# A change to a kernel

A Trainium2 kernel in Tile. Each change is traced through the code before it is run; then its result is given, and at the end why.

## The inputs

From the reference program:

~~~python
D_MODEL = 1024
BATCH = 1
SEQ = 1024
DEPTH = 2
N_A_LAYERS = DEPTH // 2
N_B_LAYERS = DEPTH - N_A_LAYERS
HG_HEADS = 8
HG_DIM = D_MODEL // HG_HEADS
HG_CHUNK = 32
SW_Q_HEADS = 16
SW_KV_HEADS = 4
SW_HEAD_DIM = D_MODEL // SW_Q_HEADS
SW_GROUP = SW_Q_HEADS // SW_KV_HEADS
SW_WINDOW = 128
REL_BUCKETS = 32
REL_MAX_DIST = 128
FFN_DIM = 2816
CONV_WIDTH = 3
ALPHA = (2.0 * DEPTH) ** 0.25
BETA = (8.0 * DEPTH) ** -0.25
LN_EPS = 1e-5
RMS_EPS = 1e-6
kernel_name = "yoco_hgrn2_swa_sink_convffn"
_drawn_inputs = setup_inputs
def setup_inputs(seed: int = 0) -> dict:
    key = jax.random.key(seed)
    ks = jax.random.split(key, 24)
    D, F = D_MODEL, FFN_DIM
    kv_dim = SW_KV_HEADS * SW_HEAD_DIM
    nrm = jax.random.normal
    x = nrm(ks[0], (BATCH, SEQ, D), jnp.float32)
    hgrn_w_in = nrm(ks[1], (N_A_LAYERS, D, 4 * D), jnp.float32) * D ** -0.5
    hgrn_w_in = hgrn_w_in.at[..., 2 * D:3 * D].multiply(BETA)
    hgrn_lb_logits = nrm(ks[2], (N_A_LAYERS + 1, D), jnp.float32) * 0.5
    hgrn_gnorm_w = 1.0 + 0.02 * nrm(ks[3], (N_A_LAYERS, HG_DIM), jnp.float32)
    hgrn_w_out = nrm(ks[4], (N_A_LAYERS, D, D), jnp.float32) * D ** -0.5 * BETA
    swa_w_q = nrm(ks[5], (N_B_LAYERS, D, D), jnp.float32) * D ** -0.5
    swa_sinks = nrm(ks[6], (N_B_LAYERS, SW_Q_HEADS), jnp.float32) * 0.5
    swa_w_out = nrm(ks[7], (N_B_LAYERS, D, D), jnp.float32) * D ** -0.5 * BETA
    shared_w_kv = nrm(ks[8], (D, 2 * kv_dim), jnp.float32) * D ** -0.5
    shared_w_kv = shared_w_kv.at[:, kv_dim:].multiply(BETA)
    rel_bias = nrm(ks[9], (REL_BUCKETS, SW_Q_HEADS), jnp.float32) * 0.5
    ffn_w_in = nrm(ks[10], (DEPTH, D, 2 * F), jnp.float32) * D ** -0.5 * BETA
    ffn_conv_w = nrm(ks[11], (DEPTH, CONV_WIDTH, 2 * F), jnp.float32) * CONV_WIDTH ** -0.5
    ffn_conv_b = nrm(ks[12], (DEPTH, 2 * F), jnp.float32) * 0.02
    ffn_w_out = nrm(ks[13], (DEPTH, F, D), jnp.float32) * F ** -0.5 * BETA
    ln_mix_g = 1.0 + 0.02 * nrm(ks[14], (DEPTH, D), jnp.float32)
    ln_mix_b = 0.02 * nrm(ks[15], (DEPTH, D), jnp.float32)
    ln_ffn_g = 1.0 + 0.02 * nrm(ks[16], (DEPTH, D), jnp.float32)
    ln_ffn_b = 0.02 * nrm(ks[17], (DEPTH, D), jnp.float32)
    return {"x": x, "hgrn_w_in": hgrn_w_in, "hgrn_lb_logits": hgrn_lb_logits,
            "hgrn_gnorm_w": hgrn_gnorm_w, "hgrn_w_out": hgrn_w_out,
            "swa_w_q": swa_w_q, "swa_sinks": swa_sinks, "swa_w_out": swa_w_out,
            "shared_w_kv": shared_w_kv, "rel_bias": rel_bias,
            "ffn_w_in": ffn_w_in, "ffn_conv_w": ffn_conv_w, "ffn_conv_b": ffn_conv_b,
            "ffn_w_out": ffn_w_out, "ln_mix_g": ln_mix_g, "ln_mix_b": ln_mix_b,
            "ln_ffn_g": ln_ffn_g, "ln_ffn_b": ln_ffn_b}
def setup_inputs(seed=0):
    import zlib
    import numpy as np
    out = dict(_drawn_inputs(seed))
    spreads = {}
    factors = {'hgrn_lb_logits': 4.483,
     'hgrn_gnorm_w': 25.717,
     'swa_sinks': 37.944,
     'rel_bias': 4.733,
     'ffn_conv_b': 8.0}
    for name, (base, spread) in spreads.items():
        noise = np.random.default_rng([zlib.crc32(name.encode()), seed]).standard_normal(out[name].shape)
        drawn = base * np.exp(spread * noise) if base else spread * noise
        out[name] = __import__('jax').numpy.asarray(drawn.astype(out[name].dtype))
    for name, factor in factors.items():
        out[name] = (out[name] * factor).astype(out[name].dtype)
    return out
~~~

## The kernel

This version passes the check below. Parts that the changes do not touch are left out, as marked.

~~~python
from contextlib import ExitStack, nullcontext
import numpy as np
import concourse.bass as bass
import concourse.tile as tile
from concourse import mybir
from concourse._compat import with_exitstack
from concourse.masks import make_identity
F32 = mybir.dt.float32
F32R = mybir.dt.float32r
U8 = mybir.dt.uint8
AF = mybir.ActivationFunctionType
ALU = mybir.AluOpType
P = 128
S = 1024
D = 1024
NB = S // P
KC = D // P
BL = 32
NH = 8
FF = 2816
NF = FF // P
ALPHA = float(4.0 ** 0.25)
LN_EPS = 1e-5
RMS_EPS = 1e-6
NEG = -3.0e38
BUCKETS = (list(range(16)) + [16] * 3 + [17] * 2 + [18] * 3 + [19] * 3 + [20] * 4 + [21] * 4
# ... lines 27 to 45 left out
class Order:
    def __init__(self):
        self.t = 0.0
        self.chains = []
    def spawn(self, gen, delay=0.0):
        task = [self.t + delay, gen]
        self.chains.append(task)
        return task
    def step(self, task):
        try:
            wait = next(task[1])
            task[0] = self.t + wait
        except StopIteration:
            task[1] = None
            self.chains.remove(task)
    def tick(self):
        for task in sorted(self.chains, key=lambda k: k[0]):
            if task[0] <= self.t:
                self.step(task)
    def finish(self, tasks):
        for task in tasks:
            while task[1] is not None:
                self.step(task)
@with_exitstack
def trunk(ctx: ExitStack, tc: tile.TileContext, a: dict, out: bass.AP):
    nc = tc.nc
    PS = bass.MemoryType.PSUM
    od = Order()
    EN = mybir.EngineType
    cp = ctx.enter_context(tc.tile_pool(name="cp", bufs=1))
    sm = ctx.enter_context(tc.tile_pool(name="sm", bufs=2))
    mmp = ctx.enter_context(tc.tile_pool(name="mmp", bufs=4, space=PS))
    axp = ctx.enter_context(tc.tile_pool(name="axp", bufs=2, space=PS))
    drp = ctx.enter_context(tc.tile_pool(name="drp", bufs=1, space=bass.MemoryType.DRAM))
    T = cp.tile([P, 2, KC, S], F32R, name="T")
    Y = cp.tile([P, 8, D], F32, name="Y")
    HL = cp.tile([P, 12, 1024], F32R, name="HL")
    ident = cp.tile([P, P], F32, name="ident")
    nhalf = cp.tile([P, 1], F32, name="nhalf")
    par = cp.tile([P, 81], F32, name="par")
    cwt = cp.tile([P, 2, 4, 2 * NF], F32, name="cwt")
    lbt = cp.tile([P, 2, NH], F32, name="lbt")
    msk = cp.tile([P, 7 * BL + P], U8, name="msk")
    h2d = drp.tile([P, 8, D], F32, name="h2d")
    ynd = drp.tile([P, 8, D], F32, name="ynd")
    gd = drp.tile([P, NF, S], F32, name="gd")
    rbd = drp.tile([16, P, 2 * P], F32, name="rbd")
    bsd = [drp.tile([P, FF // 256, 2, D], F32, name=f"bsd{l}") for l in range(2)]
    def psmm():
        return mmp.tile([P, 512], F32, name="psmm")
    def psax():
        return axp.tile([P, 1024], F32, name="psax")
    def urgent():
        return tc.high_priority(offset=300)
    ring = {"hl": 4, "raw": 0}
    tail, place = {}, {}
    def raw_tail(pool):
        tail["raw"] = [pool.tile([P, 1024], F32, name=f"raw{i}") for i in range(3)]
    def hl_at(i):
        return HL[:, 2 * i:2 * i + 2, :]
    def load(loads):
        raw = tail["raw"][ring["raw"] % 3]
        ring["raw"] += 1
        for view, src in loads(raw):
            nc.sync.dma_start(view, src)
        return raw
    def low_part(lo, src, hi, eng):
        make = lambda e: e.tensor_tensor(lo, src, hi.bitcast(F32), op=ALU.subtract)
        if isinstance(eng, list):
            eng.append(lambda: make(nc.vector))
        else:
            return make(eng or nc.vector)
    def split_into(hl, raw, eng=None):
        nc.scalar.copy(hl[:, 0], raw)
        low_part(hl[:, 1], raw, hl[:, 0], eng)
        return hl
    def split_raw(raw, eng=None):
        ring["hl"] += 1
        return split_into(hl_at((ring["hl"] - 1) % 6), raw, eng)
    def unit(loads, eng=None):
        return split_raw(load(loads), eng)
    def col_unit(w, c0, eng=None):
        wv = w.rearrange("(kc p) c -> p kc c", p=P)
        hl = unit(lambda r: [(r.rearrange("p (k c) -> p k c", k=KC), wv[:, :, c0:c0 + P])], eng)
        return hl.rearrange("p h (k c) -> p h k c", k=KC)
    def mm3(ps, st, mv, start, stop, n=512):
        nc.tensor.matmul(ps, st(0), mv(0), start=start, stop=False)
        nc.tensor.matmul(ps, st(0), mv(1), start=False, stop=False)
        nc.tensor.matmul(ps, st(1), mv(0), start=False, stop=stop)
        od.t += 3 * n / 2365.0
    def mm32(ps, lhsT, rhs, start=True, stop=True, cost=0.218, **kw):
        nc.tensor.matmul(ps, lhsT, rhs, start=start, stop=stop, **kw)
        od.t += cost
    def tr(ps, src):
        nc.tensor.transpose(ps, src, ident)
        od.t += 0.109
    def proj_T(hl, half, ps):
        for kc in range(KC):
            mm3(ps, lambda i: hl[:, i, kc, :], lambda i: T[:, i, kc, half * 512:(half + 1) * 512],
                kc == 0, kc == KC - 1)
            od.tick()
    def proj_tok(us, tp, ps):
        for i in range(2):
            for kc in range(KC):
                mm3(ps[:, i * 256:(i + 1) * 256], lambda j: T[:, j, kc, (2 * tp + i) * P:(2 * tp + i + 1) * P],
                    lambda j: us[kc // 4][:, j, kc % 4, :], kc == 0, kc == KC - 1, n=256)
                od.tick()
    def split(hi, lo, src, eng=None):
        nc.scalar.copy(hi, src)
        return low_part(lo, src, hi, eng)
    def split_scaled(hi, lo, src, scale):
        nc.scalar.activation(hi, src, AF.Copy, scale=scale)
        nc.vector.scalar_tensor_tensor(lo, src, scale, hi.bitcast(F32), op0=ALU.mult, op1=ALU.subtract)
    half_stats = {}
    def ln_half(tb, i):
        if tb not in half_stats:
            half_stats[tb] = sm.tile([P, 2, 6], F32, name="st", bufs=8)
        nc.vector.bn_stats(half_stats[tb][:, i, :], Y[:, tb, i * 512:(i + 1) * 512])
    def ln_stats(tb):
        st = half_stats.pop(tb)
        mv = sm.tile([P, 2], F32, name="mv")
        rs = sm.tile([P, 1], F32, name="rs")
        nc.vector.bn_aggr(mv, st)
        nc.vector.tensor_scalar(rs, mv[:, 1:2], 1.0, LN_EPS, op0=ALU.mult, op1=ALU.add)
        nc.gpsimd.tensor_tensor(rs, rs, nhalf, op=ALU.pow)
        return mv, rs
    def ln_normal(tb, on_scalar=False):
        y = Y[:, tb, :]
        mv, rs = ln_stats(tb)
        if on_scalar:
            ms = sm.tile([P, 1], F32, name="ms")
            nc.gpsimd.tensor_scalar(ms, mv[:, 0:1], -1.0, None, op0=ALU.mult)
            nc.gpsimd.tensor_tensor(ms, ms, rs, op=ALU.mult)
            nc.scalar.activation(y, y, AF.Identity, bias=ms, scale=rs)
            return
        for q in range(2):
            yq = y[:, q * 512:(q + 1) * 512]
            nc.vector.tensor_scalar(yq, yq, mv[:, 0:1], rs, op0=ALU.subtract, op1=ALU.mult)
# ... lines 184 to 196 left out
    def ln_mid(tb, gcol, bcol):
        ln_normal(tb)
        yield 11.0 if tb < 4 else 18.0
        hf = place["hf"](tb)
        for q in range(2):
            ln_turn(tb, hf, gcol, bcol, lambda _: psax()[:, :512], 2, (q,))
            if q == 0:
                yield 1.2
        ts = slice(tb * P, (tb + 1) * P)
        split(T[:, 0, :, ts], T[:, 1, :, ts], hf)
    def ln_rows(tbs, rows, wait, spill):
        for tb in tbs:
            for h in range(2):
                y = Y[:, tb, h * 512:(h + 1) * 512]
                for r, op in zip(rows, (ALU.mult, ALU.add)):
                    nc.vector.tensor_tensor(y, y, r[h], op=op)
                if h:
                    nc.sync.dma_start(spill[:, tb, :], Y[:, tb, :])
                yield wait
    def ln_last(tb, rows):
        y = Y[:, tb, :]
        mv, rs = ln_stats(tb)
        n = 1 if tb < NB - 1 else 2
        parts = [slice(h * D // n, (h + 1) * D // n) for h in range(n)]
        for hs in parts:
            nc.vector.scalar_tensor_tensor(y[:, hs], y[:, hs], mv[:, 0:1], rows[0][:, hs],
                                           op0=ALU.subtract, op1=ALU.mult)
        for hs in parts:
            nc.vector.scalar_tensor_tensor(y[:, hs], y[:, hs], rs, rows[1][:, hs], op0=ALU.mult, op1=ALU.add)
            nc.sync.dma_start(out[0, tb * P:(tb + 1) * P, hs], y[:, hs])
    def row_tiles(tiles, g, b):
        for r, v in zip(tiles, (g, b)):
            nc.sync.dma_start(r, bass.AP(tensor=v.tensor, offset=v.offset, ap=[[0, P], [1, D]]))
        return tiles
    def Y_to_T(h0, h1, t0, t1, eng=None):
        ts = slice(t0 * P, t1 * P)
        split(T[:, 0, h0:h1, ts], T[:, 1, h0:h1, ts], Y[:, h0:h1, ts], eng)
    def out_loads(rows, dh, kcs):
        return lambda r: [(r.rearrange("p (k c) -> p k c", c=512)[p0:p0 + n, i, :], src[:, dh * 512:(dh + 1) * 512])
                          for i, kc in enumerate(kcs) for p0, n, src in rows(kc)]
    def out_unit(rows, u, eng=None):
        hl = unit(out_loads(rows, 0, (2 * u, 2 * u + 1)), eng)
        return [hl[:, :, :512], hl[:, :, 512:]]
    def out_late(us, rows, u, TX):
        raw = load(out_loads(rows, 1, (2 * u, 2 * u + 1)))
        place = TX[:, u // 2].rearrange("p h k n -> p (h k n)")[:, u % 2 * 2048:(u % 2 + 1) * 2048]
        pair = place.rearrange("p (b h n) -> p h b n", b=2, h=2)
        split(pair[:, 0], pair[:, 1], raw.rearrange("p (b n) -> p b n", b=2))
        for b in range(2):
            us.append(place[:, b * 1024:(b + 1) * 1024].rearrange("p (h n) -> p h n", h=2))
    def out_part(ps, us, tb, kcs, first=0, last=KC - 1):
        for kc in kcs:
            mm3(ps, lambda j: T[:, j, kc, tb * P:(tb + 1) * P], lambda j: us[kc][:, j, :], kc == first, kc == last)
            od.tick()
# ... lines 251 to 254 left out
        for tb, ps in enumerate(begun):
# ... lines 256 to 281 left out
    def piece(j):
        t = HL[:, j, :] if j < 12 else tail["R"][:, j - 12, :]
        return t.rearrange("p (h n) -> p h n", h=2)
    class Up:
        def __init__(self, l, pool, rx):
            self.l, self.rx = l, rx
            self.wv = a["ffn_w_in"][l].rearrange("(kc p) c -> p kc c", p=P)
            self.TX = pool.tile([P, 3, 2, 4, 512], F32R, name="TX")
            self.W, self.raw, self.pieces = {}, {}, 0
# ... lines 291 to 319 left out
        def weights(self, fc):
            self.weight_load(fc)
            self.weight_sums(fc)
# ... lines 323 to 339 left out
        def weight_sums(self, fc):
            blocks, r1, r2 = self.raw.pop(fc)
            b11, b21, b12, b22 = r1[:, 0], r1[:, 1], r2[:, 0], r2[:, 1]
            ws = self.W[fc]
            split(ws[6][:, :512], ws[6][:, 512:], b22)
            tt(b11, b12, b11, op=sub)
            tt(b12, b22, b12, op=sub)
            tt(b22, b22, b11, op=sub)
            tt(b21, b21, b22, op=sub)
            split(blocks(1, 0), blocks(1, 1), r1)
            split(blocks(2, 0), blocks(2, 1), r2)
        def product(self, p, fc, ps):
            TX = self.TX
# ... lines 353 to 429 left out
    class Down:
        H = NF // 2
        ORDER = [1, 2, 5, 6, 7, 3, 4]
        def __init__(self, l, raw):
            self.last = l == 1
            self.w, self.sums, self.tasks, self.ahead = a["ffn_w_out"][l], bsd[l], [], []
            self.raw = list(raw)
        def begin(self, pool, banks):
            self.banks = banks
            self.R = pool.tile([P, 2, self.H, 512], F32, name="R")
            n = len(self.ahead) % 3
            self.raw = self.raw[:3 - n] + [pool.tile([P, 1024], F32, name="rd")] + self.raw[3 - n:]
        def block_a(self, dst, k, ar, ac):
            nc.sync.dma_start(dst, gd[:, ac * self.H + k, ar * 512:(ar + 1) * 512])
        def block_b(self, dst, k, br, bc):
            f0 = (br * self.H + k) * P
            nc.sync.dma_start(dst, self.w[f0:f0 + P, bc * 512:(bc + 1) * 512])
        def sum_b(self, dst, k, t):
            i, j = {1: (0, 0), 3: (0, 1), 4: (1, 0), 2: (1, 1)}[t]
            nc.sync.dma_start(dst, self.sums[:, k, i, j * 512:(j + 1) * 512])
        def operands(self, i, k):
            p = self.ORDER[i]
            R = self.R[:, :, k, :] if i > 1 else None
# ... lines 453 to 540 left out
            def shift(tb, r, op):
                if r is rows[0]:
                    nc.sync.dma_start(Y[:, tb, :], ynd[:, tb, :])
                tt(Y[:, tb, :], Y[:, tb, :], r, op=op)
# ... lines 545 to 554 left out
        def free_rows(self, j):
            return self.R[:, 0, 2 * j:2 * j + 2, :].rearrange("p a n -> p (a n)")
# ... lines 557 to 559 left out
    hgrn_pool = tc.tile_pool(name="hp", bufs=1, reuse_waits="tile")
    with tc.tile_pool(name="t", bufs=1, reuse_waits="tile") as raws, hgrn_pool as hp:
        raw_tail(raws)
        def ig_load(h, u):
            return load(lambda r: [(r.rearrange("p (k g c) -> p k g c", k=4, g=2)[:, :, g, :],
                                    w_iv[:, 4 * u:4 * u + 4, (2 + g) * D + h * P:(2 + g) * D + (h + 1) * P])
                                   for g in range(2)])
        def ig_split(raw, eng=None):
            return split_raw(raw, eng).rearrange("p h (k c) -> p h k c", k=4)
        def qf_load(h, g):
            c0 = g * D + h * P
            return load(lambda r: [(r.rearrange("p (k c) -> p k c", k=KC), w_iv[:, :, c0:c0 + P])])
        def qf_split(raw):
            return split_raw(raw).rearrange("p h (k c) -> p h k c", k=KC)
        VG = {}
        def ig_block(h, us, tp):
            if tp == 0:
                VG[h] = (hp.tile([P, NB, P], F32, name="V"), hp.tile([P, NB, P], F32, name="G"))
            V, G = VG[h]
            ps = psmm()
            proj_tok(us, tp, ps)
            pv = ps.rearrange("p (t g c) -> p t g c", t=2, g=2)
            ts = slice(2 * tp, 2 * tp + 2)
            nc.scalar.copy(V[:, ts, :], pv[:, :, 0, :])
            act = nc.scalar.activation(G[:, ts, :], pv[:, :, 1, :], AF.Sigmoid)
            return act, nc.vector.tensor_tensor(G[:, ts, :], G[:, ts, :], pv[:, :, 1, :], op=ALU.mult)
        nc.gpsimd.memset(nhalf, -0.5)
        make_identity(nc, ident)
        one = hp.tile([P, P], F32, name="one")
        nc.gpsimd.memset(one, 1.0)
        A = hp.tile([P, NB, P], F32, name="A")
        nc.gpsimd.memset(A, 0.0)
        Ab = hp.tile([P, NB, BL], F32, name="Ab")
        nc.gpsimd.memset(Ab, 0.0)
        with tc.tile_pool(name="ep", bufs=1, reuse_waits="tile") as ep:
            pr = ep.tile([81, P], F32, name="pr")
            def x_load(tb):
                nc.sync.dma_start(Y[:, tb, :], x[tb * P:(tb + 1) * P, :])
            def x_block(tb):
                ps = psax()
                for kc in range(KC):
                    tr(ps[:, kc * P:(kc + 1) * P], Y[:, tb, kc * P:(kc + 1) * P])
                ts = slice(tb * P, (tb + 1) * P)
                split(T[:, 0, :, ts], T[:, 1, :, ts], ps.rearrange("p (k t) -> p k t", k=KC))
            def x_pair(tb):
                yield 0.0
                x_block(tb)
                yield 0.5
                x_block(tb + 1)
            warm = sm.tile([P, 1], F32, name="warm")
            mf = hp.tile([P, 7 * BL + P], F32, name="kd")
            with tc.manual_schedule(engines={EN.PE, EN.SP, EN.Activation, EN.DVE}):
                for i, n in enumerate(("hgrn_lb_logits", "ln_mix_g", "ln_mix_b", "ln_ffn_g", "ln_ffn_b")):
                    nc.scalar.dma_start(pr[16 * i:16 * (i + 1), :], a[n].rearrange("r (k p) -> (r k) p", p=P))
                nc.scalar.dma_start(pr[80:81, :], a["hgrn_gnorm_w"])
# ... lines 615 to 634 left out
                nc.sync.dma_start(mf, a["masks"])
            for tp in range(1, NB // 2 - 1):
                ahead = od.spawn(x_pair(2 * tp + 2), 2.0)
                ig_block(0, us, tp)
                od.finish([ahead])
            nc.vector.tensor_copy(msk, mf)
# ... lines 641 to 643 left out
            lm = ep.tile([P, NH], F32, name="lm")
            le = ep.tile([P, 2, NH], F32, name="le")
# ... lines 646 to 654 left out
        def conv_params():
            yield 360.0
            for l in range(2):
                for k in range(2):
                    cr = hp.tile([88, P], F32, name="cr", bufs=2)
                    for j in range(2):
                        q = 2 * k + j
                        src = a["ffn_conv_w"][l, q] if q < 3 else a["ffn_conv_b"][l]
                        nc.scalar.dma_start(cr[44 * j:44 * (j + 1), :], src.rearrange("(c p) -> c p", p=P))
                    ps = psmm()
                    nc.tensor.transpose(ps[:, :88], cr, ident[:88, :88])
                    nc.vector.tensor_copy(cwt[:, l, 2 * k:2 * k + 2, :],
                                          ps[:, :88].rearrange("p (a b) -> p a b", a=2))
                    yield 0.0
            rb = hp.tile([32, 16], F32, name="rb")
            nc.scalar.dma_start(rb, a["rel_bias"])
            oh = hp.tile([32, 2 * P], F32, name="oh")
            nc.scalar.dma_start(oh, a["onehot"])
            yield 0.0
            ps = psmm()
            nc.tensor.matmul(ps[:16, :2 * P], rb, oh, start=True, stop=True)
            rl = hp.tile([16, 2 * P], F32, name="rl")
            nc.vector.tensor_copy(rl, ps[:16, :2 * P])
            nc.scalar.dma_start(rbd, rl.unsqueeze(1).to_broadcast([16, P, 2 * P]))
        params = od.spawn(conv_params())
        def qf(h, weights):
            qs = hp.tile([P, S], F32, name="qs")
            fg = hp.tile([P, S], F32, name="fg")
            kp = hp.tile([P, S], F32, name="kp")
            for half in range(2):
                ts = slice(half * 512, (half + 1) * 512)
                ps = psmm()
                proj_T(weights["f"], half, ps)
                nc.scalar.activation(fg[:, ts], ps, AF.Sigmoid)
                act = nc.scalar.activation(fg[:, ts], fg[:, ts], AF.Identity, bias=lbt[:, 0, h:h + 1],
                                           scale=lbt[:, 1, h:h + 1])
                nc.scalar.activation(kp[:, ts], fg[:, ts], AF.Identity, bias=one[:, 0:1], scale=-1.0)
                yield act, None
                ps = psmm()
                proj_T(weights["q"], half, ps)
                act = nc.scalar.activation(qs[:, ts], ps, AF.Sigmoid)
                yield act, nc.vector.tensor_tensor(qs[:, ts], qs[:, ts], ps, op=ALU.mult)
            weights["out"] = qs, fg, kp
        def recur(h, qs, fg, kp):
            qp = hp.tile([P, S], F32, name="qp")
            tot = hp.tile([P, S], F32, name="tot")
            def column_sums(ps, r, n):
                rv = r.rearrange("p (c b t) -> p c b t", b=P // BL, t=n)
                for b in range(P // BL):
                    mm32(ps[b * BL:(b + 1) * BL], one[:, :BL], rv[:, :, b, :], cost=ps.shape[1] / 2400.0,
                         tile_position=(0, b * BL))
            def place(dst, mi, src, view=lambda t: t):
                mask = view(msk[:, mi * BL:(mi + 1) * BL])
                return nc.vector.copy_predicated(dst, mask.unsqueeze(1).to_broadcast(list(dst.shape)), src)
            def scores(mi):
                ps = psax()
                pv = ps[:, :NB * BL].rearrange("p (c t) -> p c t", c=NB)
                for c in range(NB):
                    for b in range(P // BL):
                        o, bs = b * BL, slice(c * P + b * BL, c * P + (b + 1) * BL)
                        mm32(pv[o:o + BL, c, :], kp[:, bs], qp[:, bs], cost=0.03, tile_position=(0, o))
                return lambda: place(Ab, mi, pv)
            level = [fg, 0]
            def update(i):
                m = 1 << i
                nb = S // (2 * m)
                Tm, off = level
                qv = qp.rearrange("p (b u m) -> p b u m", u=2, m=m)
                kv = kp.rearrange("p (b u m) -> p b u m", u=2, m=m)
                tv = Tm[:, off:off + 2 * nb].rearrange("p (b u) -> p b u", u=2)
                nc.vector.tensor_tensor(qv[:, :, 1, :], qv[:, :, 1, :],
                                        tv[:, :, 0:1].to_broadcast([P, nb, m]), op=ALU.mult)
                (nc.gpsimd if i else nc.vector).tensor_tensor(kv[:, :, 0, :], kv[:, :, 0, :],
                                        tv[:, :, 1:2].to_broadcast([P, nb, m]), op=ALU.mult)
                noff = 0 if i == 0 else off + 2 * nb
                last = nc.vector.tensor_tensor(tot[:, noff:noff + nb], tv[:, :, 0], tv[:, :, 1], op=ALU.mult)
                level[:] = tot, noff
                return last
            yield 0.0
            r0 = hp.tile([P, S], F32, name="St")
            nc.vector.tensor_tensor(r0, qs, kp, op=ALU.mult)
            nc.vector.tensor_tensor(qp, qs, fg, op=ALU.mult)
            r1 = hp.tile([P, S // 2], F32, name="kd")
            nc.vector.tensor_tensor(r1, kp[:, 0::2], qp[:, 1::2], op=ALU.mult)
            update(0)
            r2 = hp.tile([P, 2, S // 4, 2], F32, name="og")
# ... lines 741 to 757 left out
            for i in range(2, 7):
# ... lines 759 to 761 left out
                else:
                    ps = psax()
                    pv = ps.rearrange("p (c t) -> p c t", c=NB)
                    for c in range(NB):
                        for b in range(P // (2 * m)):
                            t = c * P + 2 * m * b + m
                            for o in range(2 * m * b, 2 * m * b + m, BL):
                                mm32(ps[o:o + BL, t:t + m], kp[:, c * P + o:c * P + o + BL], qp[:, t:t + m],
                                     cost=0.03 * m / BL, tile_position=(0, o))
                    def put():
                        for b in range(P // (2 * m)):
                            o = 2 * m * b
                            nc.scalar.copy(A[o:o + m, :, o + m:o + 2 * m], pv[o:o + m, :, o + m:o + 2 * m])
                last = update(i)
                between(put() or last, 2)
                if i == 4:
                    for b in range(P // BL):
                        bs = slice(b * BL, (b + 1) * BL)
                        nc.scalar.copy(A[bs, :, bs], Ab[bs])
                yield 2.2
# ... lines 782 to 786 left out
            kd = hp.tile([P, S], F32, name="kd")
            nc.scalar.copy(kd, ps)
            yield 2.2
            V, G = VG[h]
# ... lines 791 to 794 left out
            St = hp.tile([P, NB, P], F32, name="St")
# ... lines 796 to 809 left out
            og = hp.tile([P, NB, P], F32, name="og")
            ss = sm.tile([P, NB], F32, name="ss")
            pv = ps.rearrange("p (c t) -> p c t", c=NB)
            for c in range(NB):
                nc.scalar.activation(og[:, c, :], pv[:, c, :], AF.Square, accum_out=ss[:, c:c + 1])
            nc.gpsimd.tensor_scalar(ss, ss, 1.0 / P, RMS_EPS, op0=ALU.mult, op1=ALU.add)
            nc.gpsimd.tensor_tensor(ss, ss, nhalf.to_broadcast([P, NB]), op=ALU.pow)
            nc.vector.tensor_tensor(og, pv, G, op=ALU.mult)
            between(nc.vector.tensor_tensor(og, og, ss.unsqueeze(2).to_broadcast([P, NB, P]), op=ALU.mult), 4)
            values_done[0] = h
            yield 8.0
            ps = psax()
            for c in range(NB):
                tr(ps[:, c * P:(c + 1) * P], og[:, c, :])
            if h < NH - 1:
                nc.scalar.activation(Y[:, h, :], ps, AF.Copy, scale=par[:, 80:81])
# ... lines 826 to 830 left out
        lead = [0, 3, 2, 2, 2, 2, 1, 1]
        begins = [4] + [8 * h + lead[h] for h in range(1, NH)]
        busy = {s for c in begins for s in (c - 1, c)}
        free, loads, sums, stores = {r: 0 for r in (0, 2, 4, 6)}, {}, {}, {}
        for i in range(2 * pairs):
            for s in range(8 * NH):
                for r in free:
                    at = next(n for n in range(s + 2, 9 * NH) if n not in busy and n not in sums)
                    if s not in loads and free[r] <= s and at + 1 <= begins[r] + 4:
                        break
# ... lines 841 to 843 left out
            loads[s], sums[at], stores[at + 1], free[r] = (i, r), (i, r), (i, r), at + 2
        slot_no = [-1]
        anchor, pending = {}, []
        def between(inst, n):
            with tc.issue_after(inst.ins):
                while pending and n:
                    pending.pop(0)()
                    n -= 1
        def slot_begin():
            slot_no[0] += 1
            n = slot_no[0]
            if n in stores:
                i, r = stores[n]
                nc.sync.dma_start(bsd[i // pairs][:, i % pairs, :, :], Y[:, r:r + 2, :])
            if n in loads:
                i, r = loads[n]
                for k in range(2):
                    row = (k * pairs + i % pairs) * P
                    nc.sync.dma_start(Y[:, r + k, :], a["ffn_w_out"][i // pairs][row:row + P, :])
            if n in sums:
                r = sums[n][1]
                blocks = Y[:, r:r + 2, :].rearrange("p a (b n) -> p a b n", b=2)
                (b11, b12), (b21, b22) = [(blocks[:, k, 0], blocks[:, k, 1]) for k in range(2)]
                for x, y, z in ((b11, b12, b11), (b12, b22, b12), (b22, b22, b11), (b21, b21, b22)):
                    pending.append(lambda x=x, y=y, z=z: tt(x, y, z, op=sub))
        def slot_end(act, dve, *makes):
            anchor["act"], anchor["dve"] = act, dve or anchor.get("dve", act)
            with tc.issue_after(anchor["act"].ins), tc.issue_after(anchor["dve"].ins):
                for make in makes:
                    make()
                while pending:
                    pending.pop(0)()
# ... lines 876 to 879 left out
        def out_split(raw):
            hl = split_raw(raw)
            out_us.extend([hl[:, :, :512], hl[:, :, 512:]])
        with tc.manual_schedule(engines={EN.PE, EN.SP}):
            w = {g: qf_split(raw) for g, raw in (("f", rawf), ("q", rawq))}
            nw, nraw = {}, {g: qf_load(1, k) for k, g in ((1, "f"), (0, "q"))}
            make_w = [lambda g=g: nw.update({g: qf_split(nraw[g])}) for g in "fq"]
            steps = qf(0, w)
            for k in range(4):
                slot_begin()
                slot_end(*next(steps), *(make_w[k - 1:k] if k else ()))
            for _ in steps:
                pass
            task = od.spawn(recur(0, *w["out"]))
            w = nw
            for h in range(1, NH):
                us, nw = [], {}
                raws = [ig_load(h, u) for u in range(2)]
                make_ig = [lambda u=u: us.append(ig_split(raws[u])) for u in range(2)]
                steps = qf(h, w)
                for make in ((), make_ig[:1], make_ig[1:], ()):
                    slot_begin()
                    slot_end(*next(steps), *make)
                for _ in steps:
                    pass
                if h < NH - 1:
# ... lines 906 to 910 left out
                for tp in range(NB // 2):
# ... lines 912 to 915 left out
                    slot_end(*ig_block(h, us, tp), *(make_w[tp - 1:tp] if tp else ()))
# ... lines 917 to 922 left out
        us = out_us
# ... lines 924 to 929 left out
        ps = psax()
# ... lines 931 to 934 left out
    def ffn(l, begun, us, rows, resid, gcol, bcol, end_rows, ln):
        with tc.tile_pool(name=f"t{l}", bufs=1, reuse_waits="tile") as pool:
            tail["R"] = pool.tile([P, 3, 1024], F32R, name="HT")
            tail["raw"] = [pool.tile([P, 1024], F32, name=f"rx{i}") for i in range(3)]
            down = Down(l, tail["raw"])
            with tc.tile_pool(name=f"u{l}", bufs=1, reuse_waits="tile") as pu:
# ... lines 941 to 943 left out
            with tc.tile_pool(name=f"d{l}", bufs=1, reuse_waits="tile") as pd:
# ... lines 945 to 947 left out
    def ln_next(tb, down):
        return ln_mid(tb, 48, 64)
    lns = ffn(0, begun, us, rows1, lambda tb: x[tb * P:(tb + 1) * P, :], 16, 32, None, ln_next)
    with (tc.tile_pool(name="ta", bufs=1, reuse_waits="tile") as raws,
          tc.tile_pool(name="at", bufs=1, reuse_waits="tile") as at):
        raw_tail(raws)
        Kh = at.tile([P, 2, 2, S], F32R, name="Kh")
        tri = at.tile([P, 2, P], F32, name="tri")
        nc.scalar.dma_start(tri, a["tri"])
        sk = at.tile([P, 16], F32, name="sk")
        nc.scalar.dma_start(sk, bass.AP(tensor=a["swa_sinks"].tensor, offset=0, ap=[[0, P], [1, 16]]))
        place["hf"] = lambda tb: at.tile([P, KC, P], F32, name="q", bufs=3)
        rows = []
        for v in (a["ln_ffn_g"][0], a["ln_ffn_b"][0]):
            rows.append([at.tile([P, 512], F32, name="X", bufs=4) for _ in range(2)])
# ... lines 963 to 967 left out
        Kl = at.tile([P, 2, S], F32R, name="Kl")
        Vt = at.tile([P, NB, 256], F32, name="Vt")
# ... lines 970 to 978 left out
        def k_part(half):
            ts = slice(half * 512, (half + 1) * 512)
            for c in range(2):
                ps = psmm()
                proj_T(khl[c], half, ps)
                heads = [(slice(64 * e, 64 * e + 64), slice(64 - 64 * e, 128 - 64 * e)) for e in range(2)]
                for e, (es, os) in enumerate(heads):
                    nc.scalar.copy(Kh[es, c, e, ts], ps[es])
                    nc.scalar.copy(Kh[os, c, e, ts], ps[es])
                for e, (es, os) in enumerate(heads):
                    nc.vector.tensor_tensor(Kl[es, c, ts], ps[es], Kh[es, c, e, ts].bitcast(F32), op=ALU.subtract)
        nsk = at.tile([P, 16], F32, name="nsk")
        nc.gpsimd.tensor_scalar(nsk, sk, -1.0, None, op0=ALU.mult)
        def v_part(tp):
            ps = psmm()
            proj_tok(uv, tp, ps)
            nc.scalar.copy(Vt[:, 2 * tp:2 * tp + 2, :], ps.rearrange("p (a b) -> p a b", a=2))
        wq = a["swa_w_q"][0].rearrange("(kc p) (h e) -> p kc h e", p=P, e=64)
        W0 = at.tile([P, 2, 4, P], F32, name="W0")
        bfs = {}
        def bias_load(c):
            pp, r = divmod(c, 4)
            bfs[c] = at.tile([P, 2, P], F32, name="bf", bufs=3)
            nc.sync.dma_start(bfs[c], bass.AP(tensor=rbd.tensor, offset=rbd.offset + (8 * pp + r) * 2 * P * P + P - 1,
                                              ap=[[2 * P - 1, P], [8 * P * P, 2], [1, P]]))
        lows = []
        def q_unit(c):
            bias_load(c)
            pp, r = divmod(c, 4)
            ring["hl"] = (2, 3, 4, 5, 0, 1, 4, 5)[c]
            hl = unit(lambda t: [(t.rearrange("p (k g e) -> p k g e", k=KC, g=2)[:, :, g, :],
                                  wq[:, :, 8 * pp + 4 * g + r, :]) for g in range(2)], lows)
            return hl.rearrange("p h (k c) -> p h k c", k=KC)
        def q_proj(hl):
            qs, done = [], []
            yield qs, done
            for half in range(2):
                q = at.tile([P, 2, 512], F32R, name="q", bufs=3)
# ... lines 1017 to 1026 left out
        def q_split(q, ps):
            heads = [(slice(64 * e, 64 * e + 64), slice(64 - 64 * e, 128 - 64 * e)) for e in range(2)]
            for e, (es, os) in enumerate(heads):
                nc.scalar.activation(q[es, e, :], ps[es], AF.Copy, scale=0.125)
            for e, (es, os) in enumerate(heads):
                nc.vector.scalar_tensor_tensor(q[os, e, :], ps[es], 0.125, q[es, e, :].bitcast(F32),
                                               op0=ALU.mult, op1=ALU.subtract)
        def attend(c, bp, q):
            pp, r = divmod(c, 4)
            ps = psax()
            pv = ps.rearrange("p (e j s) -> p e j s", e=2, j=2)
            for jj in range(2):
                j = 2 * bp + jj
                lo = P if j == 0 else 0
                qs, ks = slice((j % 4) * P, (j % 4 + 1) * P), slice((j - 1) * P + lo, (j + 1) * P)
                for e in range(2):
                    nc.tensor.matmul(pv[:, e, jj, lo:], q[bp // 2][:, e, qs], Kh[:, pp, e, ks], start=True, stop=False)
                for e in range(2):
                    es = slice(64 * e, 64 * e + 64)
                    nc.tensor.matmul(pv[:, e, jj, lo:], q[bp // 2][es, e, qs], Kl[es, pp, ks], start=False, stop=True)
            X = at.tile([P, 2, 2, P], F32, name="X", bufs=4)
            nc.scalar.copy(X, pv[:, :, :, P:])
            yield
            j0 = 1 if bp == 0 else 0
# ... lines 1051 to 1059 left out
            nm = sm.tile([P, 2, 2], F32, name="nm")
            se = sm.tile([P, 2, 2], F32, name="se")
            dn = sm.tile([P, 2, 2], F32, name="dn")
# ... lines 1063 to 1081 left out
            W = W0 if bp % 2 else Y[:, NB - 1, :].rearrange("p (k g s) -> p k g s", k=2, g=4)
# ... lines 1083 to 1102 left out
        def rows2(k):
            pp, r = divmod(k, 4)
            return [(64 * e, 64, wo2[(8 * pp + 4 * e + r) * 64:(8 * pp + 4 * e + r + 1) * 64, :]) for e in range(2)]
# ... lines 1106 to 1125 left out
        def make_lows():
            while lows:
                lows.pop(0)()
        flight = []
        with tc.manual_schedule(engines={EN.PE, EN.Activation, EN.DVE, EN.Pool}):
# ... lines 1131 to 1151 left out
            nc.scalar.activation(sm.tile([P, 1], F32, name="warm"), nhalf, AF.Exp)
# ... lines 1153 to 1213 left out
    def ln_end(tb, down):
        ln_last(tb, [down.free_rows(j) for j in range(2)])
    ffn(1, begun, us, rows2, lambda tb: h2d[:, tb, :], 24, 40, (a["ln_ffn_g"][1], a["ln_ffn_b"][1]), ln_end)
_INS = ["x", "hgrn_w_in", "hgrn_lb_logits", "hgrn_gnorm_w", "hgrn_w_out", "swa_w_q", "swa_sinks", "swa_w_out",
        "shared_w_kv", "rel_bias", "ffn_w_in", "ffn_conv_w", "ffn_conv_b", "ffn_w_out",
        "ln_mix_g", "ln_mix_b", "ln_ffn_g", "ln_ffn_b"]
def build(arrays):
    import concourse.bacc as bacc
    nc = bacc.Bacc("TRN2", target_bir_lowering=False, num_devices=1, dynamic_dma_scratch_size=1024)
    aps = {n: nc.dram_tensor(f"in_{n}_dram", v.shape, mybir.dt.from_np(v.dtype), kind="ExternalInput").ap()
           for n, v in arrays.items()}
    out = nc.dram_tensor("out_0_dram", (1, S, D), F32, kind="ExternalOutput").ap()
    with tile.TileContext(nc) as tc, tc.manual_schedule(engines={mybir.EngineType.PE}):
        trunk(tc, aps, out)
    return nc
def kernel(**inputs):
    from concourse.bass_utils import run_bass_kernel_spmd
    arrays = {n: np.ascontiguousarray(inputs[n]) for n in _INS}
    arrays.update(constant_arrays())
    nc = build(arrays)
    r = run_bass_kernel_spmd(nc, [{f"in_{n}_dram": v for n, v in arrays.items()}], core_ids=[0])
    return r.results[0]["out_0_dram"]
~~~

## The check

Each version is built for the chip and then run in the instruction-level simulator with its race detector on. The run must end, and the outputs must be finite and agree with the reference within bounds. A version can fail by a data race, a semaphore race, a deadlock, NaN or inf, wrong values, a read of memory that it has not written, or a refusal by the build. The simulator fills memory that was never written with NaN and refuses most reads of bytes that still belong to an earlier tile. Tile gives a tile its slot at its first write; tiles of one tag take their slots in the order in which the code first writes them, while other ready work may be reordered; a deadlock over slots is found when the kernel is built. The race detector takes semaphore waits and drains, with what follows from them, as order. Queue order serves between TensorE's matmuls and transposes, except in the row-tile case below; on another engine it does not order a compute instruction's write after an earlier compute instruction's read, whatever the distance. It also counts as data races, when nothing orders them, two engines on one PSUM bank and 32-partition quadrant, reads included; two matmuls from different row tiles of one tiling mode into one bank and quadrant; and two Pool instructions in which different Q7 cores both read or both write the same 16 partitions, the cores being counted from each operand's start partition. A wait on an engine's compute instruction covers its earlier compute instructions. Most reads of SBUF or PSUM bytes last written under another tensor's name are refused, padding included.

## Change 1, to the kernel above

~~~diff
--- before.py
+++ after.py
@@ -580,9 +580,9 @@
             proj_tok(us, tp, ps)
             pv = ps.rearrange("p (t g c) -> p t g c", t=2, g=2)
             ts = slice(2 * tp, 2 * tp + 2)
+            nc.scalar.activation(G[:, ts, :], pv[:, :, 1, :], AF.Sigmoid)
             nc.scalar.copy(V[:, ts, :], pv[:, :, 0, :])
-            act = nc.scalar.activation(G[:, ts, :], pv[:, :, 1, :], AF.Sigmoid)
-            return act, nc.vector.tensor_tensor(G[:, ts, :], G[:, ts, :], pv[:, :, 1, :], op=ALU.mult)
+            nc.vector.tensor_tensor(G[:, ts, :], G[:, ts, :], pv[:, :, 1, :], op=ALU.mult)
         nc.gpsimd.memset(nhalf, -0.5)
         make_identity(nc, ident)
         one = hp.tile([P, P], F32, name="one")
@@ -609,9 +609,6 @@
             warm = sm.tile([P, 1], F32, name="warm")
             mf = hp.tile([P, 7 * BL + P], F32, name="kd")
             with tc.manual_schedule(engines={EN.PE, EN.SP, EN.Activation, EN.DVE}):
-                for i, n in enumerate(("hgrn_lb_logits", "ln_mix_g", "ln_mix_b", "ln_ffn_g", "ln_ffn_b")):
-                    nc.scalar.dma_start(pr[16 * i:16 * (i + 1), :], a[n].rearrange("r (k p) -> (r k) p", p=P))
-                nc.scalar.dma_start(pr[80:81, :], a["hgrn_gnorm_w"])
                 nc.scalar.copy(warm, nhalf)
                 x_load(0)
                 raw0 = ig_load(0, 0)
@@ -632,6 +629,9 @@
                 for tb in range(6, NB):
                     x_load(tb)
                 rawq = qf_load(0, 0)
+                for i, n in enumerate(("hgrn_lb_logits", "ln_mix_g", "ln_mix_b", "ln_ffn_g", "ln_ffn_b")):
+                    nc.sync.dma_start(pr[16 * i:16 * (i + 1), :], a[n].rearrange("r (k p) -> (r k) p", p=P))
+                nc.sync.dma_start(pr[80:81, :], a["hgrn_gnorm_w"])
                 nc.sync.dma_start(mf, a["masks"])
             for tp in range(1, NB // 2 - 1):
                 ahead = od.spawn(x_pair(2 * tp + 2), 2.0)
@@ -655,26 +655,30 @@
         def conv_params():
             yield 360.0
             for l in range(2):
+                crs = []
                 for k in range(2):
-                    cr = hp.tile([88, P], F32, name="cr", bufs=2)
+                    crs.append(hp.tile([88, P], F32, name="cr", bufs=2))
                     for j in range(2):
                         q = 2 * k + j
                         src = a["ffn_conv_w"][l, q] if q < 3 else a["ffn_conv_b"][l]
-                        nc.scalar.dma_start(cr[44 * j:44 * (j + 1), :], src.rearrange("(c p) -> c p", p=P))
+                        nc.scalar.dma_start(crs[k][44 * j:44 * (j + 1), :], src.rearrange("(c p) -> c p", p=P))
+                yield 10.0
+                for k, cr in enumerate(crs):
                     ps = psmm()
                     nc.tensor.transpose(ps[:, :88], cr, ident[:88, :88])
                     nc.vector.tensor_copy(cwt[:, l, 2 * k:2 * k + 2, :],
                                           ps[:, :88].rearrange("p (a b) -> p a b", a=2))
-                    yield 0.0
+                    yield 3.0
             rb = hp.tile([32, 16], F32, name="rb")
             nc.scalar.dma_start(rb, a["rel_bias"])
             oh = hp.tile([32, 2 * P], F32, name="oh")
             nc.scalar.dma_start(oh, a["onehot"])
-            yield 0.0
+            yield 10.0
             ps = psmm()
             nc.tensor.matmul(ps[:16, :2 * P], rb, oh, start=True, stop=True)
             rl = hp.tile([16, 2 * P], F32, name="rl")
             nc.vector.tensor_copy(rl, ps[:16, :2 * P])
+            yield 3.0
             nc.scalar.dma_start(rbd, rl.unsqueeze(1).to_broadcast([16, P, 2 * P]))
         params = od.spawn(conv_params())
         def qf(h, weights):
@@ -686,14 +690,15 @@
                 ps = psmm()
                 proj_T(weights["f"], half, ps)
                 nc.scalar.activation(fg[:, ts], ps, AF.Sigmoid)
-                act = nc.scalar.activation(fg[:, ts], fg[:, ts], AF.Identity, bias=lbt[:, 0, h:h + 1],
-                                           scale=lbt[:, 1, h:h + 1])
+                nc.scalar.activation(fg[:, ts], fg[:, ts], AF.Identity, bias=lbt[:, 0, h:h + 1],
+                                     scale=lbt[:, 1, h:h + 1])
                 nc.scalar.activation(kp[:, ts], fg[:, ts], AF.Identity, bias=one[:, 0:1], scale=-1.0)
-                yield act, None
+                yield
                 ps = psmm()
                 proj_T(weights["q"], half, ps)
-                act = nc.scalar.activation(qs[:, ts], ps, AF.Sigmoid)
-                yield act, nc.vector.tensor_tensor(qs[:, ts], qs[:, ts], ps, op=ALU.mult)
+                nc.scalar.activation(qs[:, ts], ps, AF.Sigmoid)
+                nc.vector.tensor_tensor(qs[:, ts], qs[:, ts], ps, op=ALU.mult)
+                yield
             weights["out"] = qs, fg, kp
         def recur(h, qs, fg, kp):
             qp = hp.tile([P, S], F32, name="qp")
@@ -705,7 +710,7 @@
                          tile_position=(0, b * BL))
             def place(dst, mi, src, view=lambda t: t):
                 mask = view(msk[:, mi * BL:(mi + 1) * BL])
-                return nc.vector.copy_predicated(dst, mask.unsqueeze(1).to_broadcast(list(dst.shape)), src)
+                nc.vector.copy_predicated(dst, mask.unsqueeze(1).to_broadcast(list(dst.shape)), src)
             def scores(mi):
                 ps = psax()
                 pv = ps[:, :NB * BL].rearrange("p (c t) -> p c t", c=NB)
@@ -727,9 +732,8 @@
                 (nc.gpsimd if i else nc.vector).tensor_tensor(kv[:, :, 0, :], kv[:, :, 0, :],
                                         tv[:, :, 1:2].to_broadcast([P, nb, m]), op=ALU.mult)
                 noff = 0 if i == 0 else off + 2 * nb
-                last = nc.vector.tensor_tensor(tot[:, noff:noff + nb], tv[:, :, 0], tv[:, :, 1], op=ALU.mult)
+                nc.vector.tensor_tensor(tot[:, noff:noff + nb], tv[:, :, 0], tv[:, :, 1], op=ALU.mult)
                 level[:] = tot, noff
-                return last
             yield 0.0
             r0 = hp.tile([P, S], F32, name="St")
             nc.vector.tensor_tensor(r0, qs, kp, op=ALU.mult)
@@ -772,8 +776,9 @@
                         for b in range(P // (2 * m)):
                             o = 2 * m * b
                             nc.scalar.copy(A[o:o + m, :, o + m:o + 2 * m], pv[o:o + m, :, o + m:o + 2 * m])
-                last = update(i)
-                between(put() or last, 2)
+                update(i)
+                put()
+                between(2)
                 if i == 4:
                     for b in range(P // BL):
                         bs = slice(b * BL, (b + 1) * BL)
@@ -815,9 +820,11 @@
             nc.gpsimd.tensor_scalar(ss, ss, 1.0 / P, RMS_EPS, op0=ALU.mult, op1=ALU.add)
             nc.gpsimd.tensor_tensor(ss, ss, nhalf.to_broadcast([P, NB]), op=ALU.pow)
             nc.vector.tensor_tensor(og, pv, G, op=ALU.mult)
-            between(nc.vector.tensor_tensor(og, og, ss.unsqueeze(2).to_broadcast([P, NB, P]), op=ALU.mult), 4)
             values_done[0] = h
-            yield 8.0
+            between(4)
+            yield 5.0
+            nc.vector.tensor_tensor(og, og, ss.unsqueeze(2).to_broadcast([P, NB, P]), op=ALU.mult)
+            yield 3.0
             ps = psax()
             for c in range(NB):
                 tr(ps[:, c * P:(c + 1) * P], og[:, c, :])
@@ -836,19 +843,18 @@
             for s in range(8 * NH):
                 for r in free:
                     at = next(n for n in range(s + 2, 9 * NH) if n not in busy and n not in sums)
-                    if s not in loads and free[r] <= s and at + 1 <= begins[r] + 4:
+                    if s not in loads and free[r] <= s and at + 2 <= begins[r] + 4:
                         break
                 else:
                     continue
                 break
-            loads[s], sums[at], stores[at + 1], free[r] = (i, r), (i, r), (i, r), at + 2
+            loads[s], sums[at], stores[at + 2], free[r] = (i, r), (i, r), (i, r), at + 3
         slot_no = [-1]
-        anchor, pending = {}, []
-        def between(inst, n):
-            with tc.issue_after(inst.ins):
-                while pending and n:
-                    pending.pop(0)()
-                    n -= 1
+        pending = []
+        def between(n):
+            while pending and n:
+                pending.pop(0)()
+                n -= 1
         def slot_begin():
             slot_no[0] += 1
             n = slot_no[0]
@@ -866,13 +872,10 @@
                 (b11, b12), (b21, b22) = [(blocks[:, k, 0], blocks[:, k, 1]) for k in range(2)]
                 for x, y, z in ((b11, b12, b11), (b12, b22, b12), (b22, b22, b11), (b21, b21, b22)):
                     pending.append(lambda x=x, y=y, z=z: tt(x, y, z, op=sub))
-        def slot_end(act, dve, *makes):
-            anchor["act"], anchor["dve"] = act, dve or anchor.get("dve", act)
-            with tc.issue_after(anchor["act"].ins), tc.issue_after(anchor["dve"].ins):
-                for make in makes:
-                    make()
-                while pending:
-                    pending.pop(0)()
+        def slot_end(*makes):
+            for make in makes:
+                make()
+            between(4)
         values_done = [-1]
         wo = a["hgrn_w_out"][0]
         rows1 = lambda k: [(0, P, wo[k * P:(k + 1) * P, :])]
@@ -880,14 +883,15 @@
         def out_split(raw):
             hl = split_raw(raw)
             out_us.extend([hl[:, :, :512], hl[:, :, 512:]])
-        with tc.manual_schedule(engines={EN.PE, EN.SP}):
+        with tc.manual_schedule(engines={EN.PE, EN.SP, EN.Activation, EN.DVE, EN.Pool}):
             w = {g: qf_split(raw) for g, raw in (("f", rawf), ("q", rawq))}
             nw, nraw = {}, {g: qf_load(1, k) for k, g in ((1, "f"), (0, "q"))}
             make_w = [lambda g=g: nw.update({g: qf_split(nraw[g])}) for g in "fq"]
             steps = qf(0, w)
             for k in range(4):
                 slot_begin()
-                slot_end(*next(steps), *(make_w[k - 1:k] if k else ()))
+                next(steps)
+                slot_end(*(make_w[k - 1:k] if k else ()))
             for _ in steps:
                 pass
             task = od.spawn(recur(0, *w["out"]))
@@ -899,7 +903,8 @@
                 steps = qf(h, w)
                 for make in ((), make_ig[:1], make_ig[1:], ()):
                     slot_begin()
-                    slot_end(*next(steps), *make)
+                    next(steps)
+                    slot_end(*make)
                 for _ in steps:
                     pass
                 if h < NH - 1:
@@ -913,7 +918,8 @@
                         od.finish([task])
                         task = od.spawn(recur(h, *w["out"]))
                     slot_begin()
-                    slot_end(*ig_block(h, us, tp), *(make_w[tp - 1:tp] if tp else ()))
+                    ig_block(h, us, tp)
+                    slot_end(*(make_w[tp - 1:tp] if tp else ()))
                 w = nw
         od.finish([params])
         for half in range(2):
@@ -1035,15 +1041,15 @@
             pp, r = divmod(c, 4)
             ps = psax()
             pv = ps.rearrange("p (e j s) -> p e j s", e=2, j=2)
-            for jj in range(2):
-                j = 2 * bp + jj
-                lo = P if j == 0 else 0
-                qs, ks = slice((j % 4) * P, (j % 4 + 1) * P), slice((j - 1) * P + lo, (j + 1) * P)
-                for e in range(2):
-                    nc.tensor.matmul(pv[:, e, jj, lo:], q[bp // 2][:, e, qs], Kh[:, pp, e, ks], start=True, stop=False)
-                for e in range(2):
-                    es = slice(64 * e, 64 * e + 64)
-                    nc.tensor.matmul(pv[:, e, jj, lo:], q[bp // 2][es, e, qs], Kl[es, pp, ks], start=False, stop=True)
+            for low in range(2):
+                for jj in range(2):
+                    j = 2 * bp + jj
+                    lo = P if j == 0 else 0
+                    qs, ks = slice((j % 4) * P, (j % 4 + 1) * P), slice((j - 1) * P + lo, (j + 1) * P)
+                    for e in range(2):
+                        es = slice(64 * e, 64 * e + 64) if low else slice(0, P)
+                        nc.tensor.matmul(pv[:, e, jj, lo:], q[bp // 2][es, e, qs],
+                                         Kl[es, pp, ks] if low else Kh[:, pp, e, ks], start=not low and jj == 0, stop=bool(low) and jj == 1)
             X = at.tile([P, 2, 2, P], F32, name="X", bufs=4)
             nc.scalar.copy(X, pv[:, :, :, P:])
             yield
~~~

### Trace

**1. The hunks in order.**
- `ig_block`: sigmoid now precedes the V copy, and nothing is returned. Touches V, G and one psmm bank.
- Parameter loads into `pr` move from the scalar queue to the sync queue, after `rawq`.
- `conv_params`: both `cr` tiles (bufs=2) load first, then a yield, then the transposes. Waits are added around `rl`.
- `qf`, `place`, `update`: return values go.
- `recur`: `between(2)` follows `put()`. The `ss` multiply of `og` moves behind `yield 5.0`.
- Slot planner: `at + 1` becomes `at + 2` in the bound and in the store key. `free[r]` becomes `at + 3`.
- `between` and `slot_end` lose their anchors. `slot_end` pops at most 4.
- Manual scheduling gains Activation, DVE and Pool.
- `attend`: the loop over high and low parts is outermost, with `start=not low and jj == 0` and stop at the last low.

**2. `ig_block` and `qf`.** V and G take disjoint views of one `ps`, and G's multiply still follows its sigmoid in the code. The callers use `next(steps)` and `ig_block(h, us, tp)` without their values. No caller printed still unpacks them. Closed.

**3. `pr` on the sync queue.** The six DMAs fill rows 0 to 79 and row 80, all 81 rows, inside the same block. The use of `pr` lies in left-out lines after it, where `lm` and `le` also appear. The data wait is on the tile, so the issuing queue does not matter. Closed.

**4. `conv_params`.** For l=0, k=0 and 1 take the two `cr` slots, and both are transposed before l=1 begins. At l=1 the new tiles need only transposes that were emitted earlier. The loop index `k` also indexes `crs[k]` correctly. Rows 0:44 and 44:88 are both written before each transpose. `od.finish([params])` drains the generator, so the `rbd` store is emitted. Closed.

**5. Does moving the second `og` multiply break a reuse?** V and G have one slot each. The last read of G is `tensor_tensor(og, pv, G)`, which stays before `values_done[0] = h`. The moved multiply reads `og` and `ss`. Tag `og` is taken again by `r2` of the next `recur`, spawned after `od.finish([task])`, and `ss` has two slots. The transposes come after `yield 3.0`, hence after the multiply. Parts of `recur` are left out, but this order is printed. Closed.

**6. Can `slot_end` leave sums pending?** At most one entry of `sums` falls in a slot, because `at` requires `n not in sums`, and it appends four lambdas. `between(4)` empties those four. By induction nothing is left over before the store at `at + 2`. Closed.

**7. `attend`.** `ps` is [128, 1024] fp32, two banks, and `e` selects the bank. In bank e, the jj=0 high matmul has `start` and clears the bits of the whole bank, as the Trainium skill's PSUM page says. The jj=1 high matmul finds clear bits in columns 256:512 and overwrites. The low matmuls then add.
For bp=0, jj=0, `lo` is 128, so columns 128:256 are written, and jj=1 writes its full 256.
Row tiles: low e=0 uses rows 0:64 into bank 0 only, and low e=1 uses rows 64:128 into bank 1 only, so no two row tiles of one tiling mode meet in one bank. The stop flag has no observable effect on hardware by the same page. Closed.

**8. Does the planner still place every item?** The line setting `pairs` is left out. `row = (k * pairs + i % pairs) * P` with two halves of FF=2816, and `bsd` with `FF // 256` = 11 entries, fix it at 11, so 22 items. `begins` = [4, 11, 18, 26, 34, 42, 49, 57]. Busy slots are 3, 4, 10, 11, 17, 18, 25, 26, 33, 34, 41, 42, 48, 49, 56, 57.
New bounds on `at`: row 0 up to 6, row 2 up to 20, row 4 up to 36, row 6 up to 51.

By hand, as i: (s, at, r, new free):
- 0: (0, 2, 0, 5); 1: (1, 5, 2, 8); 2: (2, 6, 4, 9); 3: (3, 7, 6, 10)
- s=4 to 7 place nothing: row 0 would need at ≤ 6, and the other rows are not free.
- 4: (8, 12, 2, 15); 5: (9, 13, 4, 16); 6: (10, 14, 6, 17)
- 7: (15, 19, 2, 22); 8: (16, 20, 4, 23); 9: (17, 21, 6, 24)
- 10: (23, 27, 4, 30); 11: (24, 28, 6, 31)
- 12: (30, 32, 4, 35); 13: (31, 35, 6, 38)
- At s=35 row 4 is free but at=37 > 36, so only row 6 remains.
- 14: (38, 40, 6, 43); 15: (43, 45, 6, 48); 16: (48, 50, 6, 53)
- 17: the first free s is 53, at=55 > 51. No s fits.

**9. Is this an error in the hand run?** The same procedure on the old rule (at + 1, free at + 2) gives row 0 one item, row 2 four (s=1, 7, 11, 16), row 4 seven (2, 8, 14, 18, 23, 29, 33) and row 6 ten (3, 9, 15, 21, 25, 30, 34, 38, 42, 46). That totals 22, exactly `2 * pairs`. The method agrees with the passing code, and the new rule yields 1+3+5+8 = 17.

**10. What happens to items 17 to 21?** The `for s` loop has no outer `else`. It runs out with s=63, r=6 and at=65, and the assignment line executes anyway. Items 18 to 21 do the same with at=66, 67, 68, 69, overwriting `loads[63]` each time. `next` never runs dry, since the range ends at 71, so the build raises nothing here.
Slots run: 4 for head 0 plus 8 for each of seven heads, numbers 0 to 59. Slots 63, 65 to 69 and stores 67 to 71 are never reached by the printed loops. Even if slot 63 were reached, only one item could be loaded.

**11. Who reads the missing data?** Items 17 to 21 are `bsd[1][:, 6..10]`. The only printed write of `bsd` is the store in `slot_begin`. `Down(1)` has `self.sums = bsd[1]`, and `sum_b` DMAs `self.sums[:, k, i, ...]`. The body of `operands` is left out, but H is 11 and the products run over all of K, so k=6 to 10 are needed. Those DRAM bytes were written by nobody.

**12. Manual order on three more engines.** Emission order puts each old tile's last use before the next tile's first write for `cr`, `og`, V and G in the printed lines. The rest of `recur` is left out. No deadlock is shown.

**13. Weighing.** The planner fault does not depend on the schedule. Five of the 22 weight-sum blocks, all five for the second FFN, are never stored, and its down projection reads them from never-written DRAM. The accumulation rewrite in `attend` and the moved `og` multiply hold. The forecast is a refused read of unwritten memory, with NaN in the output as the alternative form of the same fault.

Verdict before the run: it reads memory that it has not written, or goes out of bounds (chance of passing: 4 in 100).

### Result

The version deadlocked.

~~~text
DeadlockException: Deadlock detected!
Tile kp_598 (needed by I-639, InstActivation from kernel.py::695) is waiting for a slot of tag 'kp' (without tag= or offset=, a tile's tag is its name) of pool 'hp' (bufs=1); all of that tag's slots are held by kp_466.
If the tiles on a line above must be live at the same time, raise bufs= for their tag or give some of them another tag.
  line 1239, in kernel: nc = build(arrays)
  line 1232, in build: with tile.TileContext(nc) as tc, tc.manual_schedule(engines={mybir.EngineType.PE}):
~~~

## Trying a fix

At kernel.py::695, Activation's first write of kp_598 waits for the one kp slot, held by kp_466. The names fit qf(1) and recur(0). Head 1 writes kp after one proj_T, about 5.2 units; recur(0) still has updates and score matmuls on the old kp. Adding EN.Activation to manual_schedule fixes that order: the write blocks later scalar copies in put(), on which the rest of recur(0) depends. Two kp slots supply the overlap and keep the manual order; recur(h) finishes before qf(h + 2). Printed fg and qs reads come early, so they need no second slot. The planner's separate fault, steps 8 to 11, is mended too: free[r] = at + 2 admits all 22 items, and slot_begin still stores before it loads.

~~~diff
--- before.py
+++ after.py
@@ -685,5 +685,5 @@
             qs = hp.tile([P, S], F32, name="qs")
             fg = hp.tile([P, S], F32, name="fg")
-            kp = hp.tile([P, S], F32, name="kp")
+            kp = hp.tile([P, S], F32, name="kp", bufs=2)
             for half in range(2):
                 ts = slice(half * 512, (half + 1) * 512)
@@ -849,5 +849,5 @@
                     continue
                 break
-            loads[s], sums[at], stores[at + 2], free[r] = (i, r), (i, r), (i, r), at + 3
+            loads[s], sums[at], stores[at + 2], free[r] = (i, r), (i, r), (i, r), at + 2
         slot_no = [-1]
         pending = []
~~~

The next head's kp no longer waits for the running recurrence. The second slot costs 4 KiB per partition; the printed tiles of this phase come to roughly 210 KiB, so it likely fits. The planner then picks the 22 old load slots, with sums at most 20, 35 and 50 on rows 2, 4 and 6, inside the bounds 20, 36 and 51. Left-out recurrence lines could hide another manual-order deadlock, which is the main risk. Chance of passing: 72 in 100.

The patched version deadlocked.

~~~text
DeadlockException: Deadlock detected!
Tile G_925 (needed by I-1002, InstActivation from kernel.py::583) is waiting for a slot of tag 'G' (without tag= or offset=, a tile's tag is its name) of pool 'hp' (bufs=1); all of that tag's slots are held by G_150.
If the tiles on a line above must be live at the same time, raise bufs= for their tag or give some of them another tag.
  line 1239, in kernel: nc = build(arrays)
  line 1232, in build: with tile.TileContext(nc) as tc, tc.manual_schedule(engines={mybir.EngineType.PE}):
~~~

### A second try, on top of the first

The kp deadlock is gone; the same slip, which it hid, shows on another tag. At kernel.py::583, ig_block's sigmoid, the first write of G_925, waits for G_150's only slot. The names fit heads 1 and 0. ig_block(1, us, 0) follows four proj_T, about 21 units, yet recur(0) has not reached its read tensor_tensor(og, pv, G). Manual Activation order puts the new sigmoid ahead of recur(0)'s remaining scalar work, which that read needs; V likewise has one slot. The recurrence must be emitted past values_done[0] = h - 1 before ig_block(h) writes its V and G. Stepping the running task there supplies this without the 8 KiB that second slots for V and G cost. Later blocks find the condition met.

~~~diff
--- before.py
+++ after.py
@@ -919,4 +919,6 @@
                         task = od.spawn(recur(h, *w["out"]))
                     slot_begin()
+                    while values_done[0] < h - 1:
+                        od.step(task)
                     ig_block(h, us, tp)
                     slot_end(*(make_w[tp - 1:tp] if tp else ()))
~~~

Each head's old V and G reads now precede the new writes in emission order, and no space is added. The task stepped is recur(h - 1), since the next spawn comes at a lead of at least 1 and after od.finish. Planned stores on rows 2, 4 and 6, at slots 22, 37 and 52, come before the forced steps at 24, 40 and 56. Left-out lines may hide a further overlap of slots, or the tail may fail. Chance of passing: 77 in 100.

The patched version passed the check.

The pass confirms that these three edits together suffice; no run tested the planner edit alone, and the patched version was not run on a chip. The patch cures both waits. It gives up part of the spread of the old `recur` over the blocks' ticks: whatever is left of it up to `values_done[0] = h - 1` is emitted in a burst before `ig_block`, and only the rest stays spread. Second slots for `V` and `G` were the other remedy. That the spawn follows `lead` rests on a left-out line.

## Why change 1 failed

The deciding rule comes from the message and the stated slot rule: a slot is taken at first write, and an engine in manual order cannot pass a blocked write. Before the change this block fixed the order of only `EN.PE` and `EN.SP`, so Activation could run `recur`'s copies ahead of a waiting write of `kp` or `G`. The exact link that closes each cycle remains likely.

On a chip. The build stops while the instructions are being ordered, so no program exists and nothing reaches a chip.

The trace in hindsight. Step 12 went wrong: "Emission order puts each old tile's last use before the next tile's first write for `cr`, `og`, V and G". The second message disproves it for G, and `kp` was never tested there, though the change fixed Activation's order. Step 5 kept G's last read ahead of `values_done[0] = h`, but nothing printed made `ig_block` wait for that value.

Steps 8 to 11 recount correctly: 17 of 22 units placed, leaving `bsd[1][:, 6..10]` unstored. That second fault is real in the code but was never run, because the build stopped first and the first try already mended it. Step 13 ranked a run-time fault first without settling whether the build finishes.

To carry over. When `manual_schedule` gains an engine, list every single-slot tile with its first write, whichever engine makes that write. Do the same for tags with more slots, against the tile whose slot the write takes. For each, look for uses of the old tile, reads and writes alike, that are emitted after that write, including those in a spawned generator not yet finished. Such a use deadlocks if it, or anything it depends on, is queued behind the blocked write; emitting every use first is the simple way to be safe.
